# A change to a kernel

A Trainium2 kernel in raw Bass. Each change is traced through the code before it is run; then its result is given, and at the end why.

## The inputs

From the reference program:

~~~python
D_MODEL = 1024
BATCH = 1
SEQ = 256
DEPTH = 1
DEC_BATCH = 1
DEC_SEQ = 32
PAST_LEN = 512
CHUNK = 64
MIX_WIDTH = D_MODEL
GLA_HEADS = 4
GLA_VALUE_WIDTH = MIX_WIDTH // 2
GLA_KEY_WIDTH = GLA_VALUE_WIDTH // 2
GLA_HEAD_K = GLA_KEY_WIDTH // GLA_HEADS
GLA_HEAD_V = GLA_VALUE_WIDTH // GLA_HEADS
GLA_LOW_RANK = 16
GLA_GATE_NORMALIZER = 16.0
FOX_WIDTH = MIX_WIDTH - GLA_VALUE_WIDTH
FOX_HEAD_DIM = 64
FOX_HEADS = FOX_WIDTH // FOX_HEAD_DIM
FOX_Q_BLOCK = 128
IN_WIDTH = 2 * GLA_KEY_WIDTH + 2 * GLA_VALUE_WIDTH + GLA_LOW_RANK + 3 * FOX_WIDTH + FOX_HEADS
N_EXPERTS = 64
N_GROUPS = 8
TOPK_GROUPS = 4
TOP_K = 8
D_EXPERT = 256
D_SHARED = 256
ROUTED_SCALE = 2.5
EXPERT_BLOCK = 256
NORM_EPS = 1e-6
kernel_name = 'gla_fox_moe_adaln_stream_step'
_drawn_inputs = setup_inputs
def setup_inputs(seed: int = 0) -> dict:
    key = jax.random.key(seed)
    ks = jax.random.split(key, 32)
    def nrm(k, shape, s):
        return jax.random.normal(k, shape, jnp.float32) * s
    nl, d = DEPTH, D_MODEL
    return {
        'x_prompt': nrm(ks[0], (BATCH, SEQ, d), 1.0),
        'x_sample': nrm(ks[1], (DEC_BATCH, DEC_SEQ, d), 1.0),
        'state_gla': nrm(ks[2], (nl, DEC_BATCH, GLA_HEADS, GLA_HEAD_K, GLA_HEAD_V), 1.0),
        'cache_fox_k': nrm(ks[3], (nl, DEC_BATCH, PAST_LEN, FOX_HEADS, FOX_HEAD_DIM), 1.0),
        'cache_fox_v': nrm(ks[4], (nl, DEC_BATCH, PAST_LEN, FOX_HEADS, FOX_HEAD_DIM), 1.0),
        'cache_fox_logf': jax.nn.log_sigmoid(3.0 + nrm(ks[5], (nl, DEC_BATCH, PAST_LEN, FOX_HEADS), 1.0)),
        'c_prompt': nrm(ks[6], (BATCH, d), 1.0),
        'c_sample': nrm(ks[7], (DEC_BATCH, d), 1.0),
        'w_ada': nrm(ks[8], (nl, d, 6 * d), 0.5 * d ** -0.5),
        'b_ada': nrm(ks[9], (nl, 6 * d), 0.02),
        'g_norm_mix': 1.0 + nrm(ks[10], (nl, d), 0.05),
        'g_norm_ffn': 1.0 + nrm(ks[11], (nl, d), 0.05),
        'w_in': nrm(ks[12], (nl, d, IN_WIDTH), d ** -0.5),
        'w_gla_gk2': nrm(ks[13], (nl, GLA_LOW_RANK, GLA_KEY_WIDTH), GLA_LOW_RANK ** -0.5),
        'b_gla_gk': nrm(ks[14], (nl, GLA_KEY_WIDTH), 0.02),
        'g_gla_out': 1.0 + nrm(ks[15], (nl, GLA_HEAD_V), 0.05),
        'b_fox_f': jax.random.uniform(ks[16], (nl, FOX_HEADS), jnp.float32, 1.0, 5.0),
        'g_fox_out': 1.0 + nrm(ks[17], (nl, FOX_WIDTH), 0.05),
        'w_out': nrm(ks[18], (nl, MIX_WIDTH, d), MIX_WIDTH ** -0.5),
        'w_router': nrm(ks[19], (nl, d, N_EXPERTS), d ** -0.5),
        'b_router': nrm(ks[20], (nl, N_EXPERTS), 0.01),
        'w_exp_gate': nrm(ks[21], (nl, N_EXPERTS, d, D_EXPERT), d ** -0.5),
        'w_exp_up': nrm(ks[22], (nl, N_EXPERTS, d, D_EXPERT), d ** -0.5),
        'w_exp_down': nrm(ks[23], (nl, N_EXPERTS, D_EXPERT, d), D_EXPERT ** -0.5),
        'w_sh_gate': nrm(ks[24], (nl, d, D_SHARED), d ** -0.5),
        'w_sh_up': nrm(ks[25], (nl, d, D_SHARED), d ** -0.5),
        'w_sh_down': nrm(ks[26], (nl, D_SHARED, d), D_SHARED ** -0.5),
        'g_final': 1.0 + nrm(ks[27], (d,), 0.05),
    }
def setup_inputs(seed=0):
    import zlib
    import numpy as np
    out = dict(_drawn_inputs(seed))
    spreads = {}
    factors = {'cache_fox_logf': 2.96, 'b_gla_gk': 4.904, 'g_gla_out': 2.952, 'g_fox_out': 3.51}
    for name, (base, spread) in spreads.items():
        noise = np.random.default_rng([zlib.crc32(name.encode()), seed]).standard_normal(out[name].shape)
        drawn = base * np.exp(spread * noise) if base else spread * noise
        out[name] = jnp.asarray(drawn.astype(out[name].dtype))
    for name, factor in factors.items():
        out[name] = (out[name] * factor).astype(out[name].dtype)
    return out
~~~

## The kernel

This version passes the check below. Parts that the changes do not touch are left out, as marked.

~~~python
from contextlib import ExitStack
import concourse.bass as bass
from concourse import mybir
ALU = mybir.AluOpType
ACT = mybir.ActivationFunctionType
AX = mybir.AxisListType.X
F32 = mybir.dt.float32
BF16 = mybir.dt.bfloat16
I32 = mybir.dt.int32
P = 128
D = 1024
KC = D // P
NP_, NS_ = 256, 32
N = NP_ + NS_
TN = [128, 128, 32]
T0 = [0, 128, 256]
PAST = 512
GH, GK, GV = 4, 64, 128
FH, FD = 8, 64
LR = 16
E, DE = 64, 256
NG, TOPG, TOPK = 8, 4, 8
RSCALE = 2.5
EPS = 1e-6
NEG = -1e30
BLK = 64
C_GQ, C_GK, C_GV, C_GG, C_LR, C_FQ, C_FK, C_FV, C_FF = 0, 256, 512, 1024, 1536, 1552, 2064, 2576, 3088
SLOT = 2048
def layer(nc, x_prompt, x_sample, state_gla, cache_fox_k, cache_fox_v, cache_fox_logf, c_prompt, c_sample,
          w_ada, b_ada, g_norm_mix, g_norm_ffn, w_in, w_gla_gk2, b_gla_gk, g_gla_out, b_fox_f, g_fox_out,
# ... lines 31 to 33 left out
    place = {"at": nc.sbuf_base + (-nc.sbuf_base) % 64}
    def sb_at(name, shape, dt, at):
        return nc.alloc_sbuf_tensor_at(name, shape, dt, offset=at)
    def sb(name, shape, dt=F32):
        size = 2 if dt == BF16 else 4
        for s in shape[1:]:
            size *= s
        at = place["at"]
        place["at"] = at + size + (-size) % 64
        return sb_at(name, shape, dt, at)
    ident = sb("ident", [P, P])
    ones = sb("ones", [P, P])
    upper = sb("upper", [P, P])
    lower = sb("lower", [P, P])
    glamask = sb("glamask", [P, BLK])
    identb = sb("identb", [P, P], BF16)
    causal = sb("causal", [P, P], BF16)
    epst = sb("epst", [P, 1])
# ... lines 52 to 67 left out
    scT = sb("scT", [P, KC, 2])
    xT = sb("xT", [P, KC, N])
    rstdB = sb("rstdB", [P, N])
    hT = sb("hT", [P, KC, N])
    base = place["at"]
    RING = base
    NSLOT = 12
    FRONT = 6
    ring = [sb_at(f"ring{i}", [P, SLOT], F32, RING + 8192 * i) for i in range(NSLOT)]
# ... lines 77 to 119 left out
    assert place["at"] <= nc.sbuf_usable_end, (place["at"], nc.sbuf_usable_end)
    place["at"] = RING + 8192 * NSLOT
    acc = sb("acc", [P, KC, N])
    h2T = sb("h2T", [P, KC, N])
    actT = sb("actT", [P, 2, N])
    sil = sb("sil", [P, 2, N])
    wT = sb("wT", [E, N])
    wm = sb("wm", [E, N])
    sc = sb("sc", [P, 3, E])
    ch = sb("ch", [P, 3, E])
    top = sb("top", [P, NG, 8])
# ... lines 131 to 134 left out
    r_c = sb("r_c", [P, E])
    r_n = sb("r_n", [P, 1])
    wrt = sb("wrt", [P, 3, E])
    yout = sb("yout", [P, 3, D])
    sq2 = sb("sq2", [P, KC, N])
    assert place["at"] <= nc.sbuf_usable_end, (place["at"], nc.sbuf_usable_end)
    psum = nc.alloc_psum_tensor("psum", [P, 8 * 512], F32)
    bank = [psum[:, 512 * i:512 * i + 512] for i in range(8)]
    ada_d = nc.dram_tensor("ada_d", [2, 6, D], F32, kind="Internal").ap()
    crow_d = nc.dram_tensor("crow_d", [2, FH, N], F32, kind="Internal").ap()
    srow_d = nc.dram_tensor("srow_d", [FH, PAST], F32, kind="Internal").ap()
    def sem(name):
        return ctx.enter_context(nc.semaphore(name))
    s = {n: sem(n) for n in (
        "x_in c_in small_in cache_in state_in consts zeros xT_ps xT_ok sq_ok ssq_ps rstd_ok rinv_ok xn_ok sc_ok ada_ps ada_row ada_out adaT_in "
        "gain_ok hT_ok z_ps z_act z_dve narrow_ps glr_ok ff_ok lf_abs lf_ln logf_ok f_out crow_ps crow_ok crow_out rows_in ones_ok "
        "tok_ps tok_act tok_dve kv_out cK_ps cK_act cK_dve gate_ps gate_x gate_abs gate_ln cum_ok gexp_ok gprod_ok klT_ps klT_ok aT_ps aT_ok "
        "upd_ps state_ok st_out go_ps go_ok sc_ps max_ok exp_ok pT_ps pT_ok po_ps po_ok ssq_act rs_act on_ok mT_ps mT_act mT_dve "
        "mix_ps x1_ok d_chain a_chain w_used x2_sq h2n_ok h2_ok rt_ps rt_sc wrt_ok wT_ps wT_ok wm_ok gu_ps sil_ok su_ok act_ok "
        "dn_ps dn_ok fin_ok y_ps y_ok out_done").split()}
    ring_in = [sem(f"ring_in{i}") for i in range(NSLOT)]
    wa = w_ada[0].rearrange("(p k) n -> p k n", k=KC)
    wi = w_in[0].rearrange("(p k) n -> p k n", k=KC)
    wo = w_out[0].rearrange("(j p) n -> p j n", p=P)
    GROUPS = [C_GQ, C_GV, C_GG, C_FQ, C_FK, C_FV]
# ... lines 160 to 169 left out
    at, slots_of, loads, owner, waits_of, turn = 0, [], [0] * NSLOT, {}, [], []
    for n, (_, w) in enumerate(pieces):
        assert w == 1 or at % 2 == 0
        sl = [(at + i) % FRONT for i in range(w)]
# ... lines 174 to 181 left out
    NPIECE = len(pieces)
    def piece_in(eng, n):
        eng.wait_ge(ring_in[slots_of[n][0]], 16 * turn[n])
    def piece(n):
        return ring[slots_of[n][0]] if pieces[n][1] == 1 else pair[slots_of[n][0] // 2]
    SHARED = 6
# ... lines 188 to 190 left out
    PER = 4
# ... lines 192 to 207 left out
    SMALL = 16 * len(small)
    NKEY = (128, 256, PAST + NS_)
    def score(u):
        b = 4 + 2 * (u % 2)
        return psum[:, 512 * b:512 * b + 1024]
    def divide(dve, i, link):
        n = TN[i]
        dve.wait_ge(s["po_ps"], 8 * i + 8)
        link(dve.reciprocal(rinv[0:n, 8 * i:8 * i + 8], rsum[0:n, 8 * i:8 * i + 8]))
        dve.tensor_tensor(o_tok[0:n, i, 512:1024].rearrange("t (h d) -> t h d", h=FH),
                          bank[2 + i % 2][0:n, :].rearrange("t (h d) -> t h d", h=FH),
                          rinv[0:n, 8 * i:8 * i + 8].unsqueeze(2).broadcast_to([n, FH, FD]), ALU.mult).then_inc(s["po_ok"], 1)
    def update(b, c):
        w = 2 * (b // 2) % 4 + c
        return bank[2 if b == 4 else b % 2][:, GV * w:GV * w + GV]
    def inter(i, q):
        if i == 2:
            return bank[q][:, 0:256]
        return bank[6 + q][:, 256 * i:256 * i + 256]
    def silu_gate(i):
        return toks[0:TN[i], 1, i, :]
    @block.sync
    def _(sp):
        for i, (src, tn) in enumerate(((x_prompt[0, 0:128], 128), (x_prompt[0, 128:256], 128), (x_sample[0], 32))):
            sp.dma_start(x_tok[0:tn, i, :], src).then_inc(s["x_in"], 16)
        for n, (src, w) in enumerate(pieces):
            if waits_of[n] >= 0:
                sp.wait_ge(s["w_used"], waits_of[n] + 1)
            dst = piece(n)[:, :]
            if w == 2:
                dst = dst.rearrange("p (k n) -> p k n", n=src.shape[2])
            sp.dma_start(dst, src).then_inc(ring_in[slots_of[n][0]], 16)
        sp.wait_ge(s["x1_ok"], KC)
        sp.wait_ge(s["kv_out"], 96)
        sp.wait_ge(s["st_out"], 64)
        sp.wait_ge(s["f_out"], 32)
        for q, w, k in ((0, w_sh_gate, KC), (1, w_sh_up, KC), (2, w_sh_down, 2)):
            sp.dma_start(ring[SHARED + q][:, :], w[0].rearrange("(p k) n -> p (k n)", k=k)).then_inc(ring_in[SHARED + q], 16)
        def expert(u, e):
            for q, w, k in ((0, w_exp_gate, KC), (1, w_exp_up, KC), (2, w_exp_down, 2)):
                src = w[0].rearrange("e (p k) n -> e p (k n)", k=k)[bass.ds(e, 1)].rearrange("e p n -> (e p) n")
                sp.dma_start(ring[3 * u + q][:, :], src).then_inc(ring_in[3 * u + q], 16)
        for u in range(PER):
            sp.wait_ge(s["w_used"], NPIECE + (1 if u == 2 else 0))
            expert(u, u)
        with sp.Fori(1, E // PER) as it:
            for u in range(PER):
                sp.wait_ge(s["w_used"], sp.snap(it * PER + (NPIECE + 1 + u + 1 - PER)))
                expert(u, sp.snap(it * PER + u))
    @block.scalar
    def _(act):
        act.dma_start(cT[:, 0, :], c_prompt[0].rearrange("(p k) -> p k", k=KC)).then_inc(s["c_in"], 16)
# ... lines 260 to 375 left out
        for i in range(3):
            act.activation(sc[0:TN[i], i, :], bank[5][0:TN[i], E * i:E * i + E], ACT.Sigmoid).then_inc(s["rt_sc"], 1)
        act.wait_ge(s["gu_ps"], 1)
        for j in range(2):
            act.activation(sil[:, j, :], bank[j][:, 0:N], ACT.Silu).then_inc(s["sil_ok"], 1)
        with act.Fori(0, E) as e:
            act.wait_ge(s["gu_ps"], act.snap(e + 2))
            act.wait_ge(s["act_ok"], act.snap(2 * e + 2))
            for j in range(2):
                act.activation(sil[:, j, :], bank[j][:, 0:N], ACT.Silu).then_inc(s["sil_ok"], 1)
        for k in range(KC):
            act.wait_ge(s["fin_ok"], k + 1)
            act.activation(sq2[:, k, :], acc[:, k, :], ACT.Square).then_inc(s["x2_sq"], 1)
        act.wait_ge(s["ssq_ps"], 3)
        act.activation(rstdB[:, :], bank[6][:, 0:N], ACT.Sqrt, bias=epst[:, 0:1], scale=1.0 / D).then_inc(s["rstd_ok"], 1)
        for i in range(3):
# ... lines 392 to 396 left out
    def _(pool):
        z = s["zeros"]
        pool.memset(ident[:, :], 0.0).then_inc(z, 1)
        pool.memset(ssq5[:, :, :], 1.0).then_inc(z, 1)
        pool.memset(identb[:, :], 0.0).then_inc(z, 1)
        pool.memset(ones[:, :], 1.0).then_inc(z, 1)
        pool.memset(causal[:, :], 0.0).then_inc(z, 1)
        pool.memset(epst[:, :], EPS).then_inc(z, 1)
        pool.wait_ge(z, 6)
        for t in (ident, identb):
            pool.affine_select(out=t[:, :], in_=t[:, :], compare_op=ALU.not_equal, fill=1.0, base=0,
                               pattern=[[-1, P]], channel_multiplier=1).then_inc(z, 1)
        pool.affine_select(out=upper[:, :], in_=ones[:, :], compare_op=ALU.is_ge, fill=0.0, base=0,
                           pattern=[[1, P]], channel_multiplier=-1).then_inc(z, 1)
        pool.affine_select(out=lower[:, :], in_=ones[:, :], compare_op=ALU.is_gt, fill=0.0, base=0,
                           pattern=[[-1, P]], channel_multiplier=1).then_inc(z, 1)
        pool.wait_ge(z, 10)
        pool.affine_select(out=glamask[0:BLK, :], in_=ones[0:BLK, 0:BLK], compare_op=ALU.is_ge, fill=0.0, base=0,
                           pattern=[[1, BLK]], channel_multiplier=-1).then_inc(z, 1)
        pool.wait_ge(z, 11)
        pool.affine_select(out=glamask[BLK:P, :], in_=ones[BLK:P, 0:BLK], compare_op=ALU.is_ge, fill=0.0, base=0,
                           pattern=[[1, BLK]], channel_multiplier=-1).then_inc(z, 1)
        pool.wait_ge(z, 12)
        pool.affine_select(out=causal[:, :], in_=causal[:, :], compare_op=ALU.is_ge, fill=NEG, base=0,
                           pattern=[[-1, P]], channel_multiplier=1).then_inc(s["consts"], 1)
        pool.wait_ge(s["consts"], 1)
        pool.memset(qA[FD:FD + 2, :, :], 1.0).then_inc(s["ones_ok"], 1)
        pool.wait_ge(s["ones_ok"], 1)
        pool.memset(kA[FD:FD + 2, :, :], 1.0).then_inc(s["ones_ok"], 1)
        pool.wait_ge(s["ones_ok"], 2)
        pool.wait_ge(s["xT_ps"], 8)
        pool.memset(kS[FD:FD + 2, :, :], 1.0).then_inc(s["ones_ok"], 1)
        pool.wait_ge(s["ones_ok"], 3)
        pool.memset(a_t[:, :, :, :, :], 0.0).then_inc(z, 1)
        pool.wait_ge(s["logf_ok"], 1)
        pool.dma_start(f_prompt[0, 0].rearrange("(i p) h -> p i h", p=P), logf[:, 0:2, :]).then_inc(s["f_out"], 16)
        pool.dma_start(f_sample[0, 0], logf[0:NS_, 2, :]).then_inc(s["f_out"], 16)
        pool.wait_ge(s["crow_ok"], 3)
        pool.dma_start(crow_d.rearrange("a h n -> h a n"), crow[:, :, :]).then_inc(s["crow_out"], 16)
        pool.dma_start(srow_d, srow[:, :]).then_inc(s["crow_out"], 16)
        pool.wait_ge(s["crow_out"], 32)
        pool.wait_ge(s["ones_ok"], 3)
        pool.dma_start(qA[FD + 1:FD + 2, :, :], crow_d[0:1]).then_inc(s["rows_in"], 16)
        pool.dma_start(kA[FD:FD + 1, :, :], crow_d[1:2]).then_inc(s["rows_in"], 16)
        pool.dma_start(kS[FD:FD + 1, :, :], srow_d.rearrange("(o h) n -> o h n", o=1)).then_inc(s["rows_in"], 16)
        pool.wait_ge(s["state_ok"], 10)
        for c in range(2):
            pool.dma_start(st_prompt[0, 0, 2 * c:2 * c + 2].rearrange("h k v -> (h k) v"), states[:, 3, c, :]).then_inc(s["st_out"], 16)
            pool.dma_start(st_sample[0, 0, 2 * c:2 * c + 2].rearrange("h k v -> (h k) v"), states[:, 5, c, :]).then_inc(s["st_out"], 16)
        pool.wait_ge(s["tok_dve"], 9)
        for q, (kp, ks_) in enumerate(((k_prompt, k_sample), (v_prompt, v_sample))):
            for i in range(2):
                pool.dma_start(kp[0, 0, 128 * i:128 * i + 128].rearrange("t h d -> t (h d)"), toks[:, 2 + q, i, :]).then_inc(s["kv_out"], 16)
            pool.dma_start(ks_[0, 0].rearrange("t h d -> t (h d)"), toks[0:NS_, 2 + q, 2, :]).then_inc(s["kv_out"], 16)
        pool.wait_ge(s["kv_out"], 96)
        pool.wait_ge(s["st_out"], 64)
        pool.wait_ge(s["f_out"], 32)
    @block.tensor
    def _(pe):
        mm, tr = nc.tensor.matmul, nc.tensor.transpose
# ... lines 457 to 464 left out
        def sumsq(src, sem_, n0):
            for k in range(KC):
                pe.wait_ge(sem_, n0 + k + 1)
                last = mm(bank[6][:, 0:N], ones[:, :], src[:, k, :], start=k == 0, stop=k == KC - 1)
            last.then_inc(s["ssq_ps"], 1)
        sumsq(sq, s["sq_ok"], 0)
        def ada(r):
            for k in range(KC):
                n = k if r == 0 else FIRST_R1 + KC * (r - 1) + k
                piece_in(pe, n)
                for j in range(4):
                    last = mm(bank[5][32 * j:32 * j + 2, :], scT[:, k, :], piece(n)[:, 512 * j:512 * j + 512],
                              start=k == 0, stop=k == KC - 1, tile_position=(0, 32 * j))
                last.then_inc(s["w_used"], 1)
            pe.wait_ge(s["w_used"], FIRST_WIN if r == 0 else FIRST_R1 + KC * r)
            mm(bank[7][0:2, 0:2], ident[:, 0:2], ident[:, 0:2], start=True, stop=True).then_inc(s["ada_ps"], 1)
# ... lines 481 to 544 left out
        def blocks():
            for b in range(5):
                i, pb, n = b // 2, 64 * (b % 2), BLK if b < 4 else NS_
                yield b, i, pb, n
        for b, i, pb, n in blocks():
# ... lines 550 to 559 left out
        for b, i, pb, n in blocks():
# ... lines 561 to 567 left out
        for b, i, pb, n in blocks():
# ... lines 569 to 598 left out
        def transposed(u):
            i, n = u // 8, TN[u // 8]
            pe.wait_ge(s["exp_ok"], u + 1)
            if u >= 2:
                pe.wait_ge(s["pT_ok"], u - 1)
            for t in range((NKEY[i] + P - 1) // P):
                w = min(P, NKEY[i] - P * t)
                last = tr(bank[u % 2][0:w, n * t:n * t + n], prob[u % 2][0:n, P * t:P * t + w], ident[0:n, 0:n])
            last.then_inc(s["pT_ps"], 1)
# ... lines 608 to 659 left out
        def gate_up(q0):
            for j in range(2):
                for w in range(2):
                    wt = ring[q0 + w][:, :].rearrange("p (k n) -> p k n", k=KC)
                    for k in range(KC):
                        last = mm(bank[j + 2 * w][:, 0:N], wt[:, k, j::2], h2T[:, k, :], start=k == 0, stop=k == KC - 1)
            last.then_inc(s["gu_ps"], 1)
        def down(q0, wait_dn):
            wt = ring[q0 + 2][:, :].rearrange("p (j n) -> p j n", j=2)
            for k in range(KC):
                wait_dn(k)
                for j in range(2):
                    last = mm(bank[5 + k % 2][:, 0:N], wt[:, j, k::KC], actT[:, j, :], start=j == 0, stop=j == 1)
                last.then_inc(s["dn_ps"], 1)
        def used(n):
            pe.wait_ge(s["dn_ps"], n)
            mm(bank[7][0:2, 0:2], ident[:, 0:2], ident[:, 0:2], start=True, stop=True).then_inc(s["w_used"], 1)
        for q in range(3):
            pe.wait_ge(ring_in[SHARED + q], 16)
        gate_up(SHARED)
        pe.wait_ge(s["act_ok"], 2)
        pe.wait_ge(s["rt_sc"], 3)
        pe.wait_ge(s["rstd_ok"], 2)
        down(SHARED, lambda k: pe.wait_ge(s["dn_ok"], k - 1) if k >= 2 else None)
        used(KC)
        pe.wait_ge(s["wrt_ok"], 3)
        for i in range(3):
            last = tr(bank[4][0:E, T0[i]:T0[i] + TN[i]], wrt[0:TN[i], i, :], ident[0:TN[i], 0:TN[i]])
        last.then_inc(s["wT_ps"], 1)
        with pe.Fori(0, E // PER) as it:
            for u in range(PER):
                e = it * PER + u
                q0 = PER and 3 * u
                for q in range(3):
                    pe.wait_ge(ring_in[q0 + q], pe.snap(16 * it + 16 * (loads[q0 + q] + 1)))
                pe.wait_ge(s["act_ok"], pe.snap(2 * e + 2))
                gate_up(q0)
                pe.wait_ge(s["wm_ok"], pe.snap(e + 1))
                mm(bank[4][:, 0:N], ones[0:E, :], wm[:, :], start=True, stop=True).then_inc(s["su_ok"], 1)
                pe.wait_ge(s["act_ok"], pe.snap(2 * e + 4))
                down(q0, lambda k: pe.wait_ge(s["dn_ok"], pe.snap(KC * e + (KC + k - 1))))
                used(pe.snap(KC * e + 2 * KC))
        sumsq(sq2, s["x2_sq"], KC)
        for i in range(3):
            for k in range(KC):
                if i == 0 and k == 0:
                    pe.wait_ge(s["h2n_ok"], 2)
                if k % 4 == 0 and i >= 1:
                    n = 2 * (i - 1) + k // 4
# ... lines 709 to 713 left out
    def _(dve):
        chain = [0]
        def link(ins):
            chain[0] += 1
            ins.then_inc(s["d_chain"], 1)
            dve.wait_ge(s["d_chain"], chain[0])
        def over_k(ap):
            return ap.unsqueeze(1).broadcast_to([P, KC, N])
# ... lines 722 to 728 left out
        def modulation(r):
            dve.wait_ge(s["small_in"], SMALL)
            dve.wait_ge(s["adaT_in"], 96 if r else 32)
            m = adaT[:, 2 * r:2 * r + 2, :, :]
            link(dve.tensor_tensor(m, m, b_adaT[:, 2 * r:2 * r + 2, :].unsqueeze(2).broadcast_to([P, 2, 2, KC]), ALU.add))
# ... lines 734 to 801 left out
        def by_block(t, c):
            return t[:, c, 0:NP_].rearrange("p (b n) -> p b n", n=BLK)
        for c in range(2):
            def col(at):
                return g_t[:, c, at:NP_:BLK].unsqueeze(2).broadcast_to([P, 4, BLK])
            def scol(at):
                return g_t[:, c, at:at + 1].broadcast_to([P, NS_])
# ... lines 809 to 821 left out
        link(dve.tensor_copy(kl_tok[:, 0:2, :], bank[4][:, :].rearrange("p (i n) -> p i n", i=2)))
        dve.tensor_copy(kl_tok[0:NS_, 2, :], bank[5][0:NS_, 0:256]).then_inc(s["klT_ok"], 1)
        dve.wait_ge(s["aT_ps"], 1)
        dve.wait_ge(s["zeros"], 13)
        mask = glamask[:, :].bitcast(I32)
        for q in range(2):
            dve.copy_predicated(a_t[:, q, 0:2, :, :].rearrange("p i c n -> p (i c) n"), mask.unsqueeze(1).broadcast_to([P, 4, BLK]),
# ... lines 829 to 851 left out
        def maxima(u):
            i, n = u // 8, TN[u // 8]
            dve.wait_ge(s["sc_ps"], u + 1)
            dve.tensor_reduce(nmax[0:n, u:u + 1], score(u)[0:n, 0:NKEY[i]], AX, ALU.max, negate=True).then_inc(s["max_ok"], 1)
# ... lines 856 to 898 left out
        dve.tensor_tensor(h2T[:, :, :], xT[:, :, :], over_k(rstdB[:, :]), ALU.mult).then_inc(s["h2n_ok"], 1)
# ... lines 900 to 914 left out
        for i in range(3):
# ... lines 916 to 932 left out
            link(dve.reciprocal(r_n[0:n, :], r_n[0:n, :]))
            dve.tensor_scalar(wrt[0:n, i, :], wrt[0:n, i, :], r_n[0:n, 0:1], RSCALE, ALU.mult, ALU.mult).then_inc(s["wrt_ok"], 1)
        for j in range(2):
            dve.wait_ge(s["sil_ok"], j + 1)
            dve.tensor_tensor(actT[:, j, :], bank[2 + j][:, 0:N], sil[:, j, :], ALU.mult).then_inc(s["act_ok"], 1)
        for k in range(KC):
            dve.wait_ge(s["dn_ps"], k + 1)
            dve.tensor_copy(acc[:, k, :], bank[5 + k % 2][:, 0:N]).then_inc(s["dn_ok"], 1)
        dve.wait_ge(s["wT_ps"], 1)
        dve.tensor_copy(wT[:, :], bank[4][0:E, 0:N]).then_inc(s["wT_ok"], 1)
        dve.wait_ge(s["wT_ok"], 1)
        with dve.Fori(0, E) as e:
            dve.tensor_scalar(wm[:, :], wT[:, :], ident[0:E, bass.ds(e, 1)], None, ALU.mult).then_inc(s["wm_ok"], 1)
            for j in range(2):
                dve.wait_ge(s["sil_ok"], dve.snap(2 * e + (3 + j)))
                dve.tensor_tensor(actT[:, j, :], bank[2 + j][:, 0:N], sil[:, j, :], ALU.mult).then_inc(s["wT_ok"], 1)
            dve.wait_ge(s["su_ok"], dve.snap(e + 1))
            for j in range(2):
                dve.wait_ge(s["wT_ok"], dve.snap(2 * e + (2 + j)))
                dve.tensor_tensor(actT[:, j, :], bank[4][:, 0:N], actT[:, j, :], ALU.mult).then_inc(s["act_ok"], 1)
            for k in range(KC):
                dve.wait_ge(s["dn_ps"], dve.snap(KC * e + (KC + k + 1)))
                dve.wait_ge(s["dn_ok"], dve.snap(KC * e + (k + 1)))
                dve.tensor_tensor(acc[:, k, :], bank[5 + k % 2][:, 0:N], acc[:, k, :], ALU.add).then_inc(s["dn_ok"], 1)
        dve.wait_ge(s["dn_ok"], KC * (E + 1))
        for k in range(KC):
            dve.scalar_tensor_tensor(out=acc[:, k, 0:NP_], in0=acc[:, k, 0:NP_], scalar=adaT[:, 5, 0, k:k + 1],
                                     in1=xT[:, k, 0:NP_], op0=ALU.mult, op1=ALU.add)
# ... lines 961 to 975 left out
_INS = ["x_prompt", "x_sample", "state_gla", "cache_fox_k", "cache_fox_v", "cache_fox_logf", "c_prompt", "c_sample",
        "w_ada", "b_ada", "g_norm_mix", "g_norm_ffn", "w_in", "w_gla_gk2", "b_gla_gk", "g_gla_out", "b_fox_f", "g_fox_out",
        "w_out", "w_router", "b_router", "w_exp_gate", "w_exp_up", "w_exp_down", "w_sh_gate", "w_sh_up", "w_sh_down", "g_final"]
_OUTS = [(1, NP_, D), (1, NS_, D), (1, 1, GH, GK, GV), (1, 1, GH, GK, GV), (1, 1, NP_, FH, FD), (1, 1, NP_, FH, FD),
         (1, 1, NP_, FH), (1, 1, NS_, FH, FD), (1, 1, NS_, FH, FD), (1, 1, NS_, FH)]
def kernel(**inputs):
# ... lines 982 to 987 left out
    for name in _INS:
        a = _np.ascontiguousarray(inputs[name])
        arrays[f"in_{name}"] = a
        args.append(nc.dram_tensor(f"in_{name}", a.shape, _mybir.dt.from_np(a.dtype), kind="ExternalInput").ap())
    for i, shape in enumerate(_OUTS):
        args.append(nc.dram_tensor(f"out_{i}", shape, F32, kind="ExternalOutput").ap())
# ... lines 994 to 997 left out
~~~

## The check

Each version is built for the chip and then run in the instruction-level simulator with its race detector on. The run must end, and the outputs must be finite and agree with the reference within bounds. A version can fail by a data race, a semaphore race, a deadlock, NaN or inf, wrong values, a read of memory that it has not written, or a refusal by the build. The simulator fills memory that was never written with NaN and refuses most reads of bytes that still belong to an earlier tile.

## Change 1, to the kernel above

~~~diff
--- before.py
+++ after.py
@@ -6,6 +6,7 @@
 AX = mybir.AxisListType.X
 F32 = mybir.dt.float32
 BF16 = mybir.dt.bfloat16
+F32R = mybir.dt.float32r
 I32 = mybir.dt.int32
 P = 128
 D = 1024
@@ -24,6 +25,9 @@
 EPS = 1e-6
 NEG = -1e30
 BLK = 64
+CAP = 64
+MAXB = -(-N // CAP)
+PAIRS = E // 2
 C_GQ, C_GK, C_GV, C_GG, C_LR, C_FQ, C_FK, C_FV, C_FF = 0, 256, 512, 1024, 1536, 1552, 2064, 2576, 3088
 SLOT = 2048
 def layer(nc, x_prompt, x_sample, state_gla, cache_fox_k, cache_fox_v, cache_fox_logf, c_prompt, c_sample,
@@ -45,6 +49,7 @@
     ones = sb("ones", [P, P])
     upper = sb("upper", [P, P])
     lower = sb("lower", [P, P])
+    before = sb("before", [P, P])
     glamask = sb("glamask", [P, BLK])
     identb = sb("identb", [P, P], BF16)
     causal = sb("causal", [P, P], BF16)
@@ -68,6 +73,7 @@
     scT = sb("scT", [P, KC, 2])
     xT = sb("xT", [P, KC, N])
     rstdB = sb("rstdB", [P, N])
+    hT_at = place["at"]
     hT = sb("hT", [P, KC, N])
     base = place["at"]
     RING = base
@@ -120,11 +126,10 @@
     assert place["at"] <= nc.sbuf_usable_end, (place["at"], nc.sbuf_usable_end)
     place["at"] = RING + 8192 * NSLOT
     acc = sb("acc", [P, KC, N])
+    h2T_at = place["at"]
     h2T = sb("h2T", [P, KC, N])
     actT = sb("actT", [P, 2, N])
     sil = sb("sil", [P, 2, N])
-    wT = sb("wT", [E, N])
-    wm = sb("wm", [E, N])
     sc = sb("sc", [P, 3, E])
     ch = sb("ch", [P, 3, E])
     top = sb("top", [P, NG, 8])
@@ -135,9 +140,33 @@
     r_c = sb("r_c", [P, E])
     r_n = sb("r_n", [P, 1])
     wrt = sb("wrt", [P, 3, E])
-    yout = sb("yout", [P, 3, D])
-    sq2 = sb("sq2", [P, KC, N])
+    posm = sb("posm", [P, 3, E + 2])
+    w_hl = sb("w_hl", [P, 3, 2, E + 2], F32R)
+    iota = sb("iota", [P, MAXB * CAP])
+    iota_i = sb("iota_i", [P, MAXB * CAP], I32)
+    mcount = sb("mcount", [1, PAIRS])
+    nx = sb("nx", [1, PAIRS])
+    nxc = sb("nxc", [1, PAIRS])
+    table = sb("table", [1, 2 * PAIRS], I32)
+    h2hl = sb("h2hl", [P, 2, 3, KC, P], F32R)
+    yout = sb_at("yout", [P, 3, D], F32, place["at"] - 4 * 6 * D)
+    sq2 = sb_at("sq2", [P, KC, N], F32, place["at"] - 4 * 3 * D)
+    def block_buffers(tag, two, late, outs):
+        def sb_late(name, shape, o):
+            return sb(name, shape) if late is None else sb_at(name, shape, F32, late + o)
+        def sb_outs(name, o):
+            return sb(name, [P, D], F32R) if outs is None else sb_at(name, [P, D], F32R, outs + o)
+        return dict(sel=[sb(f"sel{tag}{i}", [P, 3, 2, CAP], F32R) for i in range(two)],
+                    wp=[sb(f"wp{tag}{i}", [P, 3, 2, 2], F32R) for i in range(two)],
+                    comb=[sb(f"comb{tag}{i}", [P, N], F32R) for i in range(two)],
+                    ws=sb(f"ws{tag}", [P, 1]), xg=sb_late(f"xg{tag}", [P, KC, P], 0), sl=sb_late(f"sl{tag}", [P, DE], 4096),
+                    act=sb_late(f"act{tag}", [P, DE], 5120), actT=sb_late(f"actT{tag}", [P, 2, P], 6144),
+                    yhi=sb_outs(f"yhi{tag}", 0), ylo=sb_outs(f"ylo{tag}", 4096))
+    MB = block_buffers("m", 2, None, None)
+    OB = block_buffers("o", 1, h2T_at, hT_at)
+    tick = sb("tick", [1, 1])
     assert place["at"] <= nc.sbuf_usable_end, (place["at"], nc.sbuf_usable_end)
+    expert_w = [sb_at(f"expert_w{i}", [P, 3, SLOT], F32, RING + 3 * 8192 * i) for i in range(4)]
     psum = nc.alloc_psum_tensor("psum", [P, 8 * 512], F32)
     bank = [psum[:, 512 * i:512 * i + 512] for i in range(8)]
     ada_d = nc.dram_tensor("ada_d", [2, 6, D], F32, kind="Internal").ap()
@@ -150,8 +179,11 @@
         "gain_ok hT_ok z_ps z_act z_dve narrow_ps glr_ok ff_ok lf_abs lf_ln logf_ok f_out crow_ps crow_ok crow_out rows_in ones_ok "
         "tok_ps tok_act tok_dve kv_out cK_ps cK_act cK_dve gate_ps gate_x gate_abs gate_ln cum_ok gexp_ok gprod_ok klT_ps klT_ok aT_ps aT_ok "
         "upd_ps state_ok st_out go_ps go_ok sc_ps max_ok exp_ok pT_ps pT_ok po_ps po_ok ssq_act rs_act on_ok mT_ps mT_act mT_dve "
-        "mix_ps x1_ok d_chain a_chain w_used x2_sq h2n_ok h2_ok rt_ps rt_sc wrt_ok wT_ps wT_ok wm_ok gu_ps sil_ok su_ok act_ok "
-        "dn_ps dn_ok fin_ok y_ps y_ok out_done").split()}
+        "mix_ps x1_ok d_chain a_chain w_used x2_sq h2n_ok h2_ok rt_ps rt_sc wrt_ok gu_ps sil_ok act_ok "
+        "dn_ps dn_ok h2t_ps h2hi_ok h2lo_ok pos_ps pos_ok table_ok iota_ok pair_used ca_ps ca_ok oca_ps oca_ok fin_ok y_ps y_ok out_done").split()}
+    def block_sems(tag):
+        return {n: sem(n + tag) for n in "sel ws_comb xg_ps xg gu sl act at_ps at y_ps yhi ylo comb".split()}
+    MS, OS = block_sems("_m"), block_sems("_o")
     ring_in = [sem(f"ring_in{i}") for i in range(NSLOT)]
     wa = w_ada[0].rearrange("(p k) n -> p k n", k=KC)
     wi = w_in[0].rearrange("(p k) n -> p k n", k=KC)
@@ -217,6 +249,13 @@
         dve.tensor_tensor(o_tok[0:n, i, 512:1024].rearrange("t (h d) -> t h d", h=FH),
                           bank[2 + i % 2][0:n, :].rearrange("t (h d) -> t h d", h=FH),
                           rinv[0:n, 8 * i:8 * i + 8].unsqueeze(2).broadcast_to([n, FH, FD]), ALU.mult).then_inc(s["po_ok"], 1)
+    def num(eng, v):
+        return v if isinstance(v, int) else eng.snap(v)
+    def extra_blocks(eng, b):
+        b = num(eng, b)
+        further = eng.value_load(table[0:1, bass.ds(b, 1)], min_val=0, max_val=MAXB - 1)
+        cum = eng.value_load(table[0:1, bass.ds(num(eng, b + PAIRS), 1)], min_val=0, max_val=PAIRS * (MAXB - 1))
+        return further, cum
     def update(b, c):
         w = 2 * (b // 2) % 4 + c
         return bank[2 if b == 4 else b % 2][:, GV * w:GV * w + GV]
@@ -246,14 +285,15 @@
         def expert(u, e):
             for q, w, k in ((0, w_exp_gate, KC), (1, w_exp_up, KC), (2, w_exp_down, 2)):
                 src = w[0].rearrange("e (p k) n -> e p (k n)", k=k)[bass.ds(e, 1)].rearrange("e p n -> (e p) n")
-                sp.dma_start(ring[3 * u + q][:, :], src).then_inc(ring_in[3 * u + q], 16)
-        for u in range(PER):
+                sp.dma_start(expert_w[u][:, q, :], src).then_inc(ring_in[3 * u + q], 16)
+        for u in range(4):
             sp.wait_ge(s["w_used"], NPIECE + (1 if u == 2 else 0))
             expert(u, u)
-        with sp.Fori(1, E // PER) as it:
-            for u in range(PER):
-                sp.wait_ge(s["w_used"], sp.snap(it * PER + (NPIECE + 1 + u + 1 - PER)))
-                expert(u, sp.snap(it * PER + u))
+        with sp.Fori(1, PAIRS // 2) as it:
+            for u in range(2):
+                sp.wait_ge(s["pair_used"], sp.snap(it * 2 + (u - 1)))
+                expert(2 * u, sp.snap(it * 4 + 2 * u))
+                expert(2 * u + 1, sp.snap(it * 4 + 2 * u + 1))
     @block.scalar
     def _(act):
         act.dma_start(cT[:, 0, :], c_prompt[0].rearrange("(p k) -> p k", k=KC)).then_inc(s["c_in"], 16)
@@ -378,11 +418,42 @@
         act.wait_ge(s["gu_ps"], 1)
         for j in range(2):
             act.activation(sil[:, j, :], bank[j][:, 0:N], ACT.Silu).then_inc(s["sil_ok"], 1)
-        with act.Fori(0, E) as e:
-            act.wait_ge(s["gu_ps"], act.snap(e + 2))
-            act.wait_ge(s["act_ok"], act.snap(2 * e + 2))
-            for j in range(2):
-                act.activation(sil[:, j, :], bank[j][:, 0:N], ACT.Silu).then_inc(s["sil_ok"], 1)
+        for q in range(6):
+            i = q // 2
+            act.wait_ge(s["h2t_ps"], q + 1)
+            act.copy(h2hl[0:TN[i], 0, i, 4 * (q % 2):4 * (q % 2) + 4, :], bank[4 + q % 2][0:TN[i], :].rearrange("t (k p) -> t k p", k=4)).then_inc(s["h2hi_ok"], 1)
+        act.wait_ge(s["table_ok"], 1)
+        def gathered(B, S, n):
+            act.wait_ge(S["xg_ps"], n)
+            for q in range(2):
+                last = act.copy(B["xg"][:, 4 * q:4 * q + 4, :], bank[q][:, :].rearrange("p (k n) -> p k n", k=4))
+            last.then_inc(S["xg"], 1)
+        def silu(B, S, n):
+            act.wait_ge(S["gu"], n)
+            act.activation(B["sl"][:, :], bank[3][:, 0:DE], ACT.Silu).then_inc(S["sl"], 1)
+        def hidden_T(B, S, n):
+            act.wait_ge(S["at_ps"], n)
+            act.copy(B["actT"][:, :, :], bank[2][:, 0:2 * P].rearrange("p (j n) -> p j n", j=2)).then_inc(S["at"], 1)
+        def y_high(B, S, n):
+            act.wait_ge(S["y_ps"], n)
+            act.copy(B["yhi"][:, :], psum[:, 4 * 512:6 * 512]).then_inc(S["yhi"], 1)
+        gathered(MB, MS, 1)
+        def act_pair(b):
+            further, cum = extra_blocks(act, b)
+            silu(MB, MS, num(act, b + 1))
+            gathered(MB, MS, num(act, b + 2))
+            hidden_T(MB, MS, num(act, b + 1))
+            y_high(MB, MS, num(act, b + 1))
+            with act.If(further > 0):
+                with act.Fori(0, further) as j:
+                    n = act.snap(cum + j + 1)
+                    gathered(OB, OS, n)
+                    silu(OB, OS, n)
+                    hidden_T(OB, OS, n)
+                    y_high(OB, OS, n)
+        with act.Fori(0, PAIRS // 2) as it:
+            for u in range(2):
+                act_pair(it * 2 + u)
         for k in range(KC):
             act.wait_ge(s["fin_ok"], k + 1)
             act.activation(sq2[:, k, :], acc[:, k, :], ACT.Square).then_inc(s["x2_sq"], 1)
@@ -414,9 +485,12 @@
         pool.affine_select(out=glamask[0:BLK, :], in_=ones[0:BLK, 0:BLK], compare_op=ALU.is_ge, fill=0.0, base=0,
                            pattern=[[1, BLK]], channel_multiplier=-1).then_inc(z, 1)
         pool.wait_ge(z, 11)
+        pool.affine_select(out=before[:, :], in_=ones[:, :], compare_op=ALU.is_gt, fill=0.0, base=0,
+                           pattern=[[1, P]], channel_multiplier=-1).then_inc(z, 1)
+        pool.wait_ge(z, 12)
         pool.affine_select(out=glamask[BLK:P, :], in_=ones[BLK:P, 0:BLK], compare_op=ALU.is_ge, fill=0.0, base=0,
                            pattern=[[1, BLK]], channel_multiplier=-1).then_inc(z, 1)
-        pool.wait_ge(z, 12)
+        pool.wait_ge(z, 13)
         pool.affine_select(out=causal[:, :], in_=causal[:, :], compare_op=ALU.is_ge, fill=NEG, base=0,
                            pattern=[[-1, P]], channel_multiplier=1).then_inc(s["consts"], 1)
         pool.wait_ge(s["consts"], 1)
@@ -448,7 +522,19 @@
             for i in range(2):
                 pool.dma_start(kp[0, 0, 128 * i:128 * i + 128].rearrange("t h d -> t (h d)"), toks[:, 2 + q, i, :]).then_inc(s["kv_out"], 16)
             pool.dma_start(ks_[0, 0].rearrange("t h d -> t (h d)"), toks[0:NS_, 2 + q, 2, :]).then_inc(s["kv_out"], 16)
+        pool.wait_ge(s["x1_ok"], KC)
         pool.wait_ge(s["kv_out"], 96)
+        pool.iota(iota_i[:, :], pattern=[[1, MAXB * CAP]], base=0, channel_multiplier=0).then_inc(s["iota_ok"], 1)
+        pool.wait_ge(s["iota_ok"], 1)
+        pool.tensor_copy(iota[:, :], iota_i[:, :]).then_inc(s["iota_ok"], 1)
+        pool.wait_ge(s["iota_ok"], 2)
+        pool.memset(posm[:, :, :], -1.0).then_inc(s["iota_ok"], 1)
+        pool.wait_ge(s["iota_ok"], 3)
+        pool.memset(w_hl[:, :, :, :].bitcast(F32), 0.0).then_inc(s["iota_ok"], 1)
+        pool.wait_ge(s["iota_ok"], 4)
+        pool.wait_ge(s["x2_sq"], KC)
+        pool.wait_ge(s["ssq_ps"], 2)
+        pool.memset(h2hl[:, :, 2, :, :].bitcast(F32), 0.0).then_inc(s["iota_ok"], 1)
         pool.wait_ge(s["st_out"], 64)
         pool.wait_ge(s["f_out"], 32)
     @block.tensor
@@ -671,34 +757,123 @@
                 for j in range(2):
                     last = mm(bank[5 + k % 2][:, 0:N], wt[:, j, k::KC], actT[:, j, :], start=j == 0, stop=j == 1)
                 last.then_inc(s["dn_ps"], 1)
-        def used(n):
-            pe.wait_ge(s["dn_ps"], n)
-            mm(bank[7][0:2, 0:2], ident[:, 0:2], ident[:, 0:2], start=True, stop=True).then_inc(s["w_used"], 1)
         for q in range(3):
             pe.wait_ge(ring_in[SHARED + q], 16)
         gate_up(SHARED)
+        pe.wait_ge(s["rt_sc"], 3)
+        for q in range(6):
+            i = q // 2
+            if q >= 2:
+                pe.wait_ge(s["h2lo_ok"], q - 1)
+            for k in range(4):
+                last = tr(bank[4 + q % 2][0:TN[i], P * k:P * k + P], h2T[:, 4 * (q % 2) + k, T0[i]:T0[i] + TN[i]], ident[:, :])
+            last.then_inc(s["h2t_ps"], 1)
         pe.wait_ge(s["act_ok"], 2)
-        pe.wait_ge(s["rt_sc"], 3)
         pe.wait_ge(s["rstd_ok"], 2)
+        pe.wait_ge(s["h2lo_ok"], 6)
         down(SHARED, lambda k: pe.wait_ge(s["dn_ok"], k - 1) if k >= 2 else None)
-        used(KC)
+        pe.wait_ge(s["dn_ps"], KC)
+        mm(bank[7][0:2, 0:2], ident[:, 0:2], ident[:, 0:2], start=True, stop=True).then_inc(s["w_used"], 1)
         pe.wait_ge(s["wrt_ok"], 3)
-        for i in range(3):
-            last = tr(bank[4][0:E, T0[i]:T0[i] + TN[i]], wrt[0:TN[i], i, :], ident[0:TN[i], 0:TN[i]])
-        last.then_inc(s["wT_ps"], 1)
-        with pe.Fori(0, E // PER) as it:
-            for u in range(PER):
-                e = it * PER + u
-                q0 = PER and 3 * u
-                for q in range(3):
-                    pe.wait_ge(ring_in[q0 + q], pe.snap(16 * it + 16 * (loads[q0 + q] + 1)))
-                pe.wait_ge(s["act_ok"], pe.snap(2 * e + 2))
-                gate_up(q0)
-                pe.wait_ge(s["wm_ok"], pe.snap(e + 1))
-                mm(bank[4][:, 0:N], ones[0:E, :], wm[:, :], start=True, stop=True).then_inc(s["su_ok"], 1)
-                pe.wait_ge(s["act_ok"], pe.snap(2 * e + 4))
-                down(q0, lambda k: pe.wait_ge(s["dn_ok"], pe.snap(KC * e + (KC + k - 1))))
-                used(pe.snap(KC * e + 2 * KC))
+        pb = bank[4]
+        for i in range(3):
+            n = TN[i]
+            for j in range(i):
+                mm(pb[0:n, E * i:E * i + E], ones[:, 0:n], ch[:, j, :], start=j == 0, stop=False)
+            mm(pb[0:n, E * i:E * i + E], before[0:n, 0:n], ch[0:n, i, :], start=i == 0, stop=True)
+        for i in range(3):
+            last = mm(pb[0:1, 3 * E:4 * E], ones[0:TN[i], 0:1], ch[0:TN[i], i, :], start=i == 0, stop=i == 2)
+        last.then_inc(s["pos_ps"], 1)
+        pe.wait_ge(s["dn_ok"], KC)
+        pe.wait_ge(s["iota_ok"], 5)
+        pe.wait_ge(s["table_ok"], 1)
+        def gather(B, S, n, par):
+            pe.wait_ge(S["sel"], n)
+            for k in range(KC):
+                for q in range(6):
+                    last = mm(bank[k // 4][:, P * (k % 4):P * (k % 4) + P], h2hl[:, q % 2, q // 2, k, :],
+                              B["sel"][par][:, q // 2, :, :], start=q == 0, stop=q == 5)
+            last.then_inc(S["xg_ps"], 1)
+        def slots_out(B, S, par):
+            for i in range(3):
+                tr(bank[2][:, P * i:P * i + P], B["sel"][par][:, i, :, :].bitcast(F32), ident[:, :])
+            for i in range(3):
+                last = mm(bank[2][:, 3 * P:3 * P + 4], B["sel"][par][:, i, :, :], B["wp"][par][:, i, :, :], start=i == 0, stop=i == 2)
+            last.then_inc(S["ws_comb"], 1)
+        def gate_up_pair(B, S, w0):
+            for k in range(KC):
+                for x in range(2):
+                    last = mm(bank[3][CAP * x:CAP * x + CAP, :].rearrange("p (g n) -> p g n", g=2), B["xg"][:, k, CAP * x:CAP * x + CAP],
+                              expert_w[w0 + x][:, 0:2, DE * k:DE * k + DE], start=k == 0, stop=k == KC - 1,
+                              tile_position=(0, CAP * x))
+            last.then_inc(S["gu"], 1)
+        def hidden_T(B, S):
+            for j in range(2):
+                last = tr(bank[2][:, P * j:P * j + P], B["act"][:, j::2], ident[:, :])
+            last.then_inc(S["at_ps"], 1)
+        def down_pair(B, S, w0):
+            for half in range(2):
+                for j in range(2):
+                    for x in range(2):
+                        o = D * j + 512 * half
+                        last = mm(bank[4 + half][CAP * x:CAP * x + CAP, :], B["actT"][:, j, CAP * x:CAP * x + CAP],
+                                  expert_w[w0 + x][:, 2, o:o + 512], start=j == 0, stop=j == 1, tile_position=(0, CAP * x))
+            last.then_inc(S["y_ps"], 1)
+        def combine(B, par, k):
+            mm(bank[6 + k % 2][:, 0:N], B["yhi"][:, k::KC], B["comb"][par][:, :], start=True, stop=False)
+            return mm(bank[6 + k % 2][:, 0:N], B["ylo"][:, k::KC], B["comb"][par][:, :], start=False, stop=True)
+        gather(MB, MS, 1, 0)
+        def pe_pair(b, u, first):
+            further, cum = extra_blocks(pe, b)
+            slots_out(MB, MS, u)
+            for q in range(6):
+                turn_of = pe.snap(b * 8 + (16 + 16 * loads[6 * u + q] - 8 * u)) if not isinstance(b, int) else 16 + 16 * loads[6 * u + q]
+                pe.wait_ge(ring_in[6 * u + q], turn_of)
+            pe.wait_ge(MS["xg"], num(pe, b + 1))
+            gate_up_pair(MB, MS, 2 * u)
+            gather(MB, MS, num(pe, b + 2), 1 - u)
+            pe.wait_ge(MS["act"], num(pe, b + 1))
+            pe.wait_ge(MS["comb"], num(pe, b + 1))
+            hidden_T(MB, MS)
+            if not first:
+                pe.wait_ge(MS["ylo"], num(pe, b))
+                for k in range(KC):
+                    pe.wait_ge(s["ca_ok"], num(pe, b * KC + (k - KC - 2))) if not (isinstance(b, int) and b == 1 and k < 2) else None
+                    combine(MB, 1 - u, k).then_inc(s["ca_ps"], 1)
+            pe.wait_ge(MS["at"], num(pe, b + 1))
+            down_pair(MB, MS, 2 * u)
+            with pe.If(further > 0):
+                with pe.Fori(0, further) as j:
+                    n = pe.snap(cum + j + 1)
+                    pe.wait_ge(OS["sel"], n)
+                    pe.wait_ge(MS["xg"], num(pe, b + 2))
+                    gather(OB, OS, n, 0)
+                    slots_out(OB, OS, 0)
+                    pe.wait_ge(OS["xg"], n)
+                    gate_up_pair(OB, OS, 2 * u)
+                    pe.wait_ge(OS["act"], n)
+                    pe.wait_ge(OS["comb"], n)
+                    hidden_T(OB, OS)
+                    pe.wait_ge(OS["at"], n)
+                    pe.wait_ge(MS["ylo"], num(pe, b + 1))
+                    down_pair(OB, OS, 2 * u)
+                    pe.wait_ge(OS["ylo"], n)
+                    for k in range(KC):
+                        if k >= 2:
+                            pe.wait_ge(s["oca_ok"], pe.snap((cum + j) * KC + (k - 1)))
+                        elif not (isinstance(b, int) and b == 0):
+                            pe.wait_ge(s["ca_ok"], num(pe, b * KC))
+                        combine(OB, 0, k).then_inc(s["oca_ps"], 1)
+                    pe.wait_ge(s["oca_ok"], pe.snap((cum + j) * KC + KC))
+        for u in range(2):
+            pe_pair(u, u, u == 0)
+        with pe.Fori(1, PAIRS // 2) as it:
+            for u in range(2):
+                pe_pair(it * 2 + u, u, False)
+        pe.wait_ge(MS["ylo"], PAIRS)
+        for k in range(KC):
+            pe.wait_ge(s["ca_ok"], (PAIRS - 1) * KC + k - 1)
+            combine(MB, 1, k).then_inc(s["ca_ps"], 1)
         sumsq(sq2, s["x2_sq"], KC)
         for i in range(3):
             for k in range(KC):
@@ -822,7 +997,7 @@
         link(dve.tensor_copy(kl_tok[:, 0:2, :], bank[4][:, :].rearrange("p (i n) -> p i n", i=2)))
         dve.tensor_copy(kl_tok[0:NS_, 2, :], bank[5][0:NS_, 0:256]).then_inc(s["klT_ok"], 1)
         dve.wait_ge(s["aT_ps"], 1)
-        dve.wait_ge(s["zeros"], 13)
+        dve.wait_ge(s["zeros"], 14)
         mask = glamask[:, :].bitcast(I32)
         for q in range(2):
             dve.copy_predicated(a_t[:, q, 0:2, :, :].rearrange("p i c n -> p (i c) n"), mask.unsqueeze(1).broadcast_to([P, 4, BLK]),
@@ -935,26 +1110,94 @@
         for j in range(2):
             dve.wait_ge(s["sil_ok"], j + 1)
             dve.tensor_tensor(actT[:, j, :], bank[2 + j][:, 0:N], sil[:, j, :], ALU.mult).then_inc(s["act_ok"], 1)
+        dve.wait_ge(s["iota_ok"], 5)
+        for q in range(6):
+            i, k = q // 2, 4 * (q % 2)
+            dve.wait_ge(s["h2hi_ok"], q + 1)
+            dve.tensor_tensor(h2hl[0:TN[i], 1, i, k:k + 4, :], bank[4 + q % 2][0:TN[i], :].rearrange("t (k p) -> t k p", k=4),
+                              h2hl[0:TN[i], 0, i, k:k + 4, :].bitcast(F32), ALU.subtract).then_inc(s["h2lo_ok"], 1)
         for k in range(KC):
             dve.wait_ge(s["dn_ps"], k + 1)
             dve.tensor_copy(acc[:, k, :], bank[5 + k % 2][:, 0:N]).then_inc(s["dn_ok"], 1)
-        dve.wait_ge(s["wT_ps"], 1)
-        dve.tensor_copy(wT[:, :], bank[4][0:E, 0:N]).then_inc(s["wT_ok"], 1)
-        dve.wait_ge(s["wT_ok"], 1)
-        with dve.Fori(0, E) as e:
-            dve.tensor_scalar(wm[:, :], wT[:, :], ident[0:E, bass.ds(e, 1)], None, ALU.mult).then_inc(s["wm_ok"], 1)
-            for j in range(2):
-                dve.wait_ge(s["sil_ok"], dve.snap(2 * e + (3 + j)))
-                dve.tensor_tensor(actT[:, j, :], bank[2 + j][:, 0:N], sil[:, j, :], ALU.mult).then_inc(s["wT_ok"], 1)
-            dve.wait_ge(s["su_ok"], dve.snap(e + 1))
-            for j in range(2):
-                dve.wait_ge(s["wT_ok"], dve.snap(2 * e + (2 + j)))
-                dve.tensor_tensor(actT[:, j, :], bank[4][:, 0:N], actT[:, j, :], ALU.mult).then_inc(s["act_ok"], 1)
-            for k in range(KC):
-                dve.wait_ge(s["dn_ps"], dve.snap(KC * e + (KC + k + 1)))
-                dve.wait_ge(s["dn_ok"], dve.snap(KC * e + (k + 1)))
-                dve.tensor_tensor(acc[:, k, :], bank[5 + k % 2][:, 0:N], acc[:, k, :], ALU.add).then_inc(s["dn_ok"], 1)
-        dve.wait_ge(s["dn_ok"], KC * (E + 1))
+        dve.wait_ge(s["iota_ok"], 5)
+        dve.wait_ge(s["pos_ps"], 1)
+        for i in range(3):
+            n = TN[i]
+            link(dve.scalar_tensor_tensor(out=posm[0:n, i, 0:E], in0=bank[4][0:n, E * i:E * i + E], scalar=1.0, in1=ch[0:n, i, :],
+                                          op0=ALU.add, op1=ALU.mult))
+            link(dve.tensor_scalar(posm[0:n, i, 0:E], posm[0:n, i, 0:E], 1.0, None, ALU.subtract))
+            link(dve.tensor_copy(w_hl[0:n, i, 0, 0:E], wrt[0:n, i, :]))
+            link(dve.tensor_tensor(w_hl[0:n, i, 1, 0:E], wrt[0:n, i, :], w_hl[0:n, i, 0, 0:E].bitcast(F32), ALU.subtract))
+        link(dve.tensor_reduce(mcount[:, :], bank[4][0:1, 3 * E:4 * E].rearrange("o (g m) -> o g m", m=2), AX, ALU.max))
+        link(dve.tensor_scalar(nx[:, :], mcount[:, :], float(CAP), None, ALU.is_gt))
+        for j in range(2, MAXB):
+            link(dve.scalar_tensor_tensor(out=nx[:, :], in0=mcount[:, :], scalar=float(CAP * j), in1=nx[:, :], op0=ALU.is_gt, op1=ALU.add))
+        link(dve.tensor_copy(table[:, 0:PAIRS], nx[:, :]))
+        link(dve.tensor_tensor_scan(nxc[:, :], ones[0:1, 0:PAIRS], nx[:, :], 0.0, ALU.mult, ALU.add))
+        dve.tensor_tensor(table[:, PAIRS:2 * PAIRS], nxc[:, :], nx[:, :], ALU.subtract).then_inc(s["table_ok"], 1)
+        dve.wait_ge(s["table_ok"], 1)
+        def select_slots(B, S, b, par, at):
+            e2 = num(dve, b * 2)
+            dve.tensor_tensor(B["sel"][par][:, :, :, :], iota[:, at:at + CAP].unsqueeze(1).unsqueeze(1).broadcast_to([P, 3, 2, CAP])
+                              if isinstance(at, int) else iota[:, bass.ds(at, CAP)].unsqueeze(1).unsqueeze(1).broadcast_to([P, 3, 2, CAP]),
+                              posm[:, :, bass.ds(e2, 2)].unsqueeze(3).broadcast_to([P, 3, 2, CAP]), ALU.is_equal)
+            dve.tensor_copy(B["wp"][par][:, :, :, :], w_hl[:, :, :, bass.ds(e2, 2)].bitcast(F32)).then_inc(S["sel"], 1)
+        def slot_weights(B, S, par, n):
+            dve.wait_ge(S["ws_comb"], n)
+            dve.tensor_copy(B["comb"][par][:, :], bank[2][:, 0:N])
+            for x in range(2):
+                last = dve.tensor_reduce(B["ws"][CAP * x:CAP * x + CAP, :], bank[2][CAP * x:CAP * x + CAP, 3 * P + x:3 * P + 4:2], AX, ALU.add)
+            last.then_inc(S["comb"], 1)
+        def hidden(B, S, n):
+            dve.wait_ge(S["sl"], n)
+            dve.wait_ge(S["comb"], n)
+            dve.scalar_tensor_tensor(out=B["act"][:, :], in0=bank[3][:, DE:2 * DE], scalar=B["ws"][:, 0:1], in1=B["sl"][:, :],
+                                     op0=ALU.mult, op1=ALU.mult).then_inc(S["act"], 1)
+        def y_low(B, S, n):
+            dve.wait_ge(S["yhi"], n)
+            dve.tensor_tensor(B["ylo"][:, :], psum[:, 4 * 512:6 * 512], B["yhi"][:, :].bitcast(F32), ALU.subtract).then_inc(S["ylo"], 1)
+        def add(k):
+            return dve.tensor_tensor(acc[:, k, :], bank[6 + k % 2][:, 0:N], acc[:, k, :], ALU.add)
+        dve.wait_ge(s["dn_ok"], KC)
+        select_slots(MB, MS, 0, 0, 0)
+        def dve_pair(b, u, first):
+            further, cum = extra_blocks(dve, b)
+            if not first:
+                dve.wait_ge(MS["ws_comb"], num(dve, b))
+            select_slots(MB, MS, b + 1, 1 - u, 0)
+            slot_weights(MB, MS, u, num(dve, b + 1))
+            hidden(MB, MS, num(dve, b + 1))
+            if not first:
+                for k in range(KC):
+                    dve.wait_ge(s["ca_ps"], num(dve, b * KC + (k + 1 - KC)))
+                    if not (isinstance(b, int) and b == 1):
+                        dve.wait_ge(s["ca_ok"], num(dve, b * KC + (k + 1 - 2 * KC)))
+                    add(k).then_inc(s["ca_ok"], 1)
+            y_low(MB, MS, num(dve, b + 1))
+            with dve.If(further > 0):
+                with dve.Fori(0, further) as j:
+                    n = dve.snap(cum + j + 1)
+                    select_slots(OB, OS, b, 0, dve.snap((j + 1) * CAP))
+                    slot_weights(OB, OS, 0, n)
+                    hidden(OB, OS, n)
+                    y_low(OB, OS, n)
+                    if not (isinstance(b, int) and b == 0):
+                        dve.wait_ge(s["ca_ok"], num(dve, b * KC))
+                    for k in range(KC):
+                        dve.wait_ge(s["oca_ps"], dve.snap((cum + j) * KC + (k + 1)))
+                        add(k).then_inc(s["oca_ok"], 1)
+                    dve.wait_ge(s["oca_ok"], dve.snap((cum + j) * KC + KC))
+            dve.memset(tick[:, :], 0.0).then_inc(s["pair_used"], 1)
+        for u in range(2):
+            dve_pair(u, u, u == 0)
+        with dve.Fori(1, PAIRS // 2) as it:
+            for u in range(2):
+                dve_pair(it * 2 + u, u, False)
+        for k in range(KC):
+            dve.wait_ge(s["ca_ps"], (PAIRS - 1) * KC + k + 1)
+            dve.wait_ge(s["ca_ok"], (PAIRS - 2) * KC + k + 1)
+            add(k).then_inc(s["ca_ok"], 1)
+        dve.wait_ge(s["ca_ok"], PAIRS * KC)
         for k in range(KC):
             dve.scalar_tensor_tensor(out=acc[:, k, 0:NP_], in0=acc[:, k, 0:NP_], scalar=adaT[:, 5, 0, k:k + 1],
                                      in1=xT[:, k, 0:NP_], op0=ALU.mult, op1=ALU.add)
~~~

### Trace

1. Hunks in order.
 - Constants: F32R, CAP=64, MAXB=ceil(288/64)=5, PAIRS=32.
 - SBUF: `before`; `wT`/`wm` gone; new `posm`, `w_hl`, `iota`, `table`, `h2hl`. `yout` and `sq2` alias `h2hl`. MB buffers are fresh; OB buffers partly alias `h2T` and `hT`. `expert_w` lies over the ring.
 - Semaphores: `ca_*`, `oca_*`, `pos_*`, `iota_ok`, `pair_used`, and two sets, `_m` and `_o`.
 - SP: expert loads paced by `pair_used`.
 - ACT: h2 high halves (banks 4, 5), then gathered/silu/hidden_T/y_high (banks 0-5).
 - Pool: `before`, iota, memsets.
 - PE: transposes, positions (bank 4), then gather (0, 1), slots and hidden_T (2), gate_up (3), down (4, 5), combine (6, 7).
 - DVE: `zeros` 14, low halves, positions, table, pair loop, adds into `acc`.

2. Aliases. `h2hl` is 2·3·8·128·4 = 24576 bytes. `yout` starts at its first byte; `sq2` starts 12288 in and takes 9216. The first use of `sq2` has to be over before `h2hl` is filled. Pool waits `x2_sq` KC and `ssq_ps` 2 before the i=2 memset. DVE writes low halves only after `iota_ok` 5. OB takes 7168 of 9216 bytes in `h2T` and 8192 of 9216 in `hT`. The total cannot be formed with the layout partly left out.

3. Does the i=2 memset race with ACT's high-half copies? ACT waits only on `h2t_ps`. For q=4, PE first waits `h2lo_ok` ≥ 3, and DVE reaches those only after `iota_ok` 5. So the copies for i=2 follow the memset; q=0..3 touch other slices.

4. Positions. `before` keeps 1 where column > partition, so `before.T @ ch` counts earlier tokens, assuming `ch` is a 0/1 mask (its last write is in left-out lines). `posm` becomes (pos+1)·ch−1, which is −1 where unselected. Padded columns 64, 65 hold −1, so the extra selection at e2=64 in the last trip is all zero and in bounds. `table` holds extra blocks up to 4 and exclusive prefixes; the `value_load` limits match.

5. Weight loads. The load for pair p waits `pair_used` ≥ p−1, i.e. pair p−2 finished. PE's `ring_in` value is 16+16·loads at pairs 0 and 1, 32+16·loads at pairs 2 (16+16) and 3 (24+16−8=32). The DVE tick follows `y_low`, which follows `yhi`, which follows `y_ps`, so PE has finished with the weights.

6. Banks 0-5 per pair.
 - Gather b+2 writes banks 0, 1 after `MS["xg"]` ≥ b+1.
 - Bank 2: `hidden_T` waits `act` and `comb`; the next `slots_out` comes after `at`.
 - Bank 3: the next `gate_up_pair` comes after `act`.
 - Banks 4, 5: down at pair b follows `ylo` ≥ b. At pair 0 they follow `table_ok` and `dn_ok` KC.
 - Overflow blocks wait the matching OS semaphores, plus `MS["xg"]` b+2 and `MS["ylo"]` b+1.
 Each of these reuses is ordered behind its reader.

7. Selection buffers. DVE at pair b rewrites `sel[1-u]` after `ws_comb` ≥ b, when pair b−1 has been transposed. `comb[u]` was last read by the combine of pair b−2, and DVE waited `ca_ps` for that in trip b−1. `yhi` is rewritten after `y_ps`, and the previous combine precedes that on PE, whose matmuls complete in order.

8. Banks 6 and 7. Is a bank reread-safe before the next combine writes it? Number combines globally: at pair b, step k, c = 8(b−1)+k. It writes bank 6+k%2, last written by c−2. DVE's add of c−2 reads that bank, and `ca_ok` reaches c−1 when that add is complete. The required wait is therefore c−1 = 8b+k−9.

9. The code waits `num(pe, b * KC + (k - KC - 2))`, which is 8b+k−10 = c−2. That is one short. By hand:
 - b=1, k=0, 1: no wait, correct, both banks are free (c=0, 1).
 - b=1, k=2: waits for 8+2−10 = 0, which always passes. It needs 1.
 - b=1, k=3: waits 1, needs 2.
 - b=2, k=1: c=9, waits 7, needs 8.
 - b=31, k=7: c=247, waits 245, needs 246.
 The other two sites differ. The tail waits `(PAIRS - 1) * KC + k - 1`, exactly c−1 with c=248+k. The overflow loop waits `(cum + j) * KC + (k - 1)`, also exact.

10. Does any other wait order add(c−2) before combine c? In `pe_pair(1, ...)` the waits before the loop are `MS["act"]` ≥ 2, `MS["comb"]` ≥ 2 and `MS["ylo"]` ≥ 1. On DVE in `dve_pair(1, ...)` these come from `slot_weights`, `hidden` and the previous trip's `y_low`, all issued before `add(0)`. Inside the loop PE does combine 0, 1, 2 with only `ca_ok` ≥ 0 between. `add(0)` itself waits `ca_ps` ≥ 1 and then reads `bank[6][:, 0:N]`. So combine 2's write into bank 6 and `add(0)`'s read are both released by combine 0, with nothing between them. If pair 0 overflows, its block uses these banks earlier and ends at `oca_ok`; it adds no edge between `add(0)` and combine 2.

11. The two accesses touch the same bytes on all four quadrants of bank 6. The Trainium skill's PSUM page says a TensorE write and a VectorE read of one bank × quadrant at the same time raise `PSUM_COLLISION`, and that the hardware does not arbitrate. The missing edge exists on every schedule.

12. Could a deadlock come first? PE's h2 transposes need `h2lo_ok`; DVE reaches those after the shared `sil_ok` multiplies, whose `gu_ps` was already sent. ACT reaches h2hi after its shared Silu. Pool's memsets need only `x1_ok`, `kv_out`, `x2_sq` and `ssq_ps`. `dn_ps`, `pos_ps`, `table_ok` and then `sel` follow in order. No cycle precedes pair 1.

13. Other legality. New PSUM reads are on ACT and DVE only; Pool touches SBUF. `act` at [128,256] with `j::2` gives 128 columns. `tile_position=(0, CAP * x)` matches output start 64x. Bank 2 uses 388 of 512 columns. No refusal shows in the printed lines.

14. Ranking. The only definite fault is the `ca_ok` wait one too small in `pe_pair`: the first unordered pair is combine k=2 of pair 1 against `add(0)` in bank 6. It recurs at every later step with k ≥ 2, where the wait is c−2. Wrong sums would follow only from that overlap, so the race detector should meet it first. The forecast is a data race on PSUM.

Verdict before the run: it fails with a data race (chance of passing: 4 in 100).

### Result

The version failed with a data race.

~~~text
PsumBankConflict: PSUM bank conflict (core 0): DVE READ(psum) and the earlier PE WRITE(psum) both use PSUM bank 6, partitions 0-31, and nothing orders them: the earlier instruction is PE instruction #1125 and engine DVE is only synchronized with PE instructions through #1121.
Prior Instruction I-2479 :  PE Matmult out=[dt.float32@psum_set+3072:[[4096, 128], [1, 288]]] in=[dt.float32r@combm0_163_set:[[288, 128], [1, 288]], dt.float32r@ylom_171_set+2:[[1024, 128], [8, 128]]] start_tensor_calc=False stop_tensor_calc=True tile_size=(128, 128) tile_position=(0, 0)  update:S[ca_ps]++1
Current Instruction I-4145 : DVE TensorTensor wait:S[ca_ps]>=1 out=[dt.float32@acc_134_set:[[2304, 128], [1, 288]]] in=[dt.float32@psum_set+3072:[[4096, 128], [1, 288]], dt.float32@acc_134_set:[[2304, 128], [1, 288]]] op=AluOpType.add  update:S[ca_ok]++1
~~~

## Why change 1 failed

Another version passed the same check. Against the failing version:

~~~diff
--- before.py
+++ after.py
@@ -838,7 +838,7 @@
             if not first:
                 pe.wait_ge(MS["ylo"], num(pe, b))
                 for k in range(KC):
-                    pe.wait_ge(s["ca_ok"], num(pe, b * KC + (k - KC - 2))) if not (isinstance(b, int) and b == 1 and k < 2) else None
+                    pe.wait_ge(s["ca_ok"], num(pe, b * KC + (k - KC - 1))) if not (isinstance(b, int) and b == 1 and k < 2) else None
                     combine(MB, 1 - u, k).then_inc(s["ca_ps"], 1)
             pe.wait_ge(MS["at"], num(pe, b + 1))
             down_pair(MB, MS, 2 * u)
~~~

Pair 1's combines alternate banks 6 and 7 through `bank[6 + k % 2]`. Combine c may write its bank only once add c−2 has read it, which needs `ca_ok` ≥ c−1; with c = 8(b−1)+k that is 8b+k−9. The failing line waits for `b * KC + (k - KC - 2)`, 8b+k−10, one short. At b=1, k=2 it waits for 0, so combine 2 can follow combine 0 while `add(0)`, released by `S[ca_ps]>=1`, still reads bank 6.

The message names that pair. The matmul reads `combm0` and `ylom` at +2, so k=2 of pair 1. Each combine is two matmuls, so #1121 ends combine 0 and #1125 ends combine 2; DVE knows only #1121.

The deciding rule, one add behind per reused bank, comes from the code. The repair's `(k - KC - 1)` gives 8b+k−9, 1 at k=2, which orders the read before the write at every trip. That cures the cause. The replaced expert loop had the exact count, `KC * e + (KC + k - 1)`.

On a chip (not run) this is real harm whenever the two overlap: the Trainium skill's PSUM page says TensorE and VectorE on one bank and quadrant at once raise `PSUM_COLLISION`, unarbitrated, and colliding reads mostly get wrong data.

The trace in hindsight. The forecast was right, and by the true cause. Steps 8 to 10 decided it: c−1 needed, c−2 waited, and no other edge before combine 2. The values 0 for 1, 1 for 2, 7 for 8 and 245 for 246 recount correctly, as do the exact tail and overflow waits. Step 10's "the waits before the loop are" is not a full list: `pe_pair(1, ...)` also waits there for `ring_in`, `MS["xg"]` ≥ 2 and `MS["sel"]` ≥ 3, none of which comes after `add(0)`, so its conclusion stands. Step 12 is false in "Pool's memsets need only": their code also waits for `iota_ok`, and they queue behind `state_ok` 10 and `tok_dve` 9. Step 4 assumed `ch` is a 0/1 mask, step 2 left the space total open, and step 12's order crosses left-out lines. The repaired version passing settles, for the simulator, the space total, legality and the absence of deadlock.

To carry over. When two alternating PSUM banks are guarded by a counting semaphore, number the writes across trips and check that write c waits for c−1 finished reads, at the first reuse and in every copy of the wait.
